# A change to a kernel

A Trainium2 kernel in Tile. Each change is traced through the code before it is run; then its result is given, and at the end why.

## The reference

~~~python
import numpy as np
from scipy.special import erf
def setup_inputs():
    batch, seq, dim = (32, 512, 2048)
    return {'x': np.random.randn(batch, seq, dim).astype(np.float32)}
def reference(x: np.ndarray) -> np.ndarray:
    half_dim = x.shape[-1] // 2
    x1, x2 = (x[..., :half_dim].copy(), x[..., half_dim:].copy())
    gelu_x1 = 0.5 * x1 * (1 + erf(x1 / np.sqrt(2)))
    return (gelu_x1 * x2).astype(np.float32)
import numpy as _np_drawn
_drawn = setup_inputs
def setup_inputs():
    _np_drawn.random.seed(182683824)
    return _drawn()
~~~

## The kernel

This version passes the check below.

~~~python
from contextlib import ExitStack
import concourse.bass as bass
import concourse.tile as tile
from concourse import bass_utils, mybir
from concourse._compat import with_exitstack
GELU = mybir.ActivationFunctionType.Gelu
@with_exitstack
def kernel_body(
    ctx: ExitStack,
    tc: tile.TileContext,
    x: bass.AP,
    out: bass.AP,
):
    nc = tc.nc
    P = nc.NUM_PARTITIONS
    x_flat = x.flatten_outer_dims()
    out_flat = out.flatten_outer_dims()
    n_rows, dim = x_flat.shape
    half = dim // 2
    R = 8
    x_t = x_flat.rearrange("(n p r) d -> n p r d", p=P, r=R)
    o_t = out_flat.rearrange("(n p r) d -> n p r d", p=P, r=R)
    n_tiles = x_t.shape[0]
    x_bufs = [nc.alloc_sbuf_tensor(f"x{k}_tile", [P, R, dim], x.dtype) for k in range(2)]
    o_bufs = [nc.alloc_sbuf_tensor(f"o{k}_tile", [P, R, half], out.dtype) for k in range(2)]
    loaded = [nc.alloc_semaphore(f"loaded{k}") for k in range(2)]
    stored = [nc.alloc_semaphore(f"stored{k}") for k in range(2)]
    gelu_done = nc.alloc_semaphore("gelu_done")
    mul_done = nc.alloc_semaphore("mul_done")
    tail_stored = nc.alloc_semaphore("tail_stored")
    n = {sem.name: 0 for sem in [*loaded, *stored, gelu_done, mul_done, tail_stored]}
    def counted(ins, sem, by):
        ins.then_inc(sem, by)
        n[sem.name] += by
    def load(i, rows, sem):
        counted(
            nc.sync.dma_start(out=x_bufs[i % 2][:, rows, :], in_=x_t[i][:, rows, :]), sem, 16
        )
    def store(queue, i, rows, sem):
        queue.wait_ge(mul_done, n[mul_done.name])
        counted(
            queue.dma_start(out=o_t[i][:, rows, :], in_=o_bufs[i % 2][:, rows, :]), sem, 16
        )
    nc.scalar.preload_act_table(GELU)
    own = nc.sync.dma_start(out=x_bufs[0][:, 0:4, :], in_=x_t[0][:, 0:4, :])
    with tc.tile_critical() as section:
        load(0, slice(4, 8), loaded[0])
        load(1, slice(0, 8), loaded[1])
    tc.declare_no_dep(section, own.ins, reason="it loads other rows")
    tc.close()
    tc.compile()
    for i in range(n_tiles):
        k = i % 2
        last = i == n_tiles - 1
        pieces = i == 0 or last
        steps = ((0, 2), (2, 4), (4, 8)) if pieces else ((0, 5), (5, 8))
        if i >= 2:
            nc.scalar.wait_ge(stored[k], n[stored[k].name])
        for lo, hi in steps:
            rows = slice(lo, hi)
            if lo == (4 if i == 0 else 0):
                nc.scalar.wait_ge(loaded[k], n[loaded[k].name])
            counted(
                nc.scalar.activation(
                    out=o_bufs[k][:, rows, :], in_=x_bufs[k][:, rows, :half], func=GELU
                ),
                gelu_done,
                1,
            )
            nc.vector.wait_ge(gelu_done, n[gelu_done.name])
            counted(
                nc.vector.tensor_mul(
                    out=o_bufs[k][:, rows, :],
                    in0=o_bufs[k][:, rows, :],
                    in1=x_bufs[k][:, rows, half:],
                ),
                mul_done,
                1,
            )
            if pieces and hi % 4 == 0:
                if last:
                    store(nc.sync, i, slice(hi - 4, hi), tail_stored)
                else:
                    store(nc.scalar, i, slice(hi - 4, hi), stored[k])
        if not pieces:
            if i == n_tiles - 2:
                store(nc.sync, i, slice(0, R), tail_stored)
            else:
                store(nc.scalar, i, slice(0, R), stored[k])
        if i + 2 < n_tiles:
            nc.sync.wait_ge(mul_done, n[mul_done.name])
            load(i + 2, slice(0, R), loaded[k])
    nc.scalar.drain()
    for sem in (*loaded, *stored):
        nc.scalar.sem_clear(sem)
    nc.vector.drain()
    nc.vector.sem_clear(gelu_done)
    nc.sync.sem_clear(mul_done)
    nc.sync.wait_ge(tail_stored, n[tail_stored.name]).then_inc(
        tail_stored, -n[tail_stored.name]
    )
_INS = ['x']
_OUTS = [((32, 512, 1024), 'float32')]
def kernel(**inputs):
    import numpy as _np
    import concourse.bacc as _bacc
    import concourse.tile as _tile
    from concourse import mybir as _mybir
    from concourse.bass_utils import run_bass_kernel_spmd as _run
    nc = _bacc.Bacc("TRN2", target_bir_lowering=False, num_devices=1)
    arrays, args = {}, []
    for name in _INS:
        a = _np.ascontiguousarray(inputs[name])
        if a.dtype.kind in "iu":
            a = a.astype(_np.int64)
        arrays[f"in_{name}_dram"] = a
        args.append(nc.dram_tensor(f"in_{name}_dram", a.shape, _mybir.dt.from_np(a.dtype), kind="ExternalInput").ap())
    for i, (shape, dtype) in enumerate(_OUTS):
        dt = _mybir.dt.from_np(_np.dtype(dtype))
        args.append(nc.dram_tensor(f"out_{i}_dram", shape, dt, kind="ExternalOutput").ap())
    with _tile.TileContext(nc) as tc:
        kernel_body(tc, *args)
    r = _run(nc, [arrays], core_ids=[0])
    got = tuple(r.results[0][f"out_{i}_dram"] for i in range(len(_OUTS)))
    return got[0]
~~~

## The check

Each version is built for the chip and then run in the instruction-level simulator with its race detector on. The run must end, and the outputs must be finite and agree with the reference within bounds. A version can fail by a data race, a semaphore race, a deadlock, NaN or inf, wrong values, a read of memory that it has not written, or a refusal by the build. The simulator fills memory that was never written with NaN and refuses most reads of bytes that still belong to an earlier tile. Tile gives a tile its slot at its first write; tiles of one tag take their slots in the order in which the code first writes them, while other ready work may be reordered; a deadlock over slots is found when the kernel is built. The race detector takes semaphore waits and drains, with what follows from them, as order. Queue order serves between TensorE's matmuls and transposes, except in the row-tile case below; on another engine it does not order a compute instruction's write after an earlier compute instruction's read, whatever the distance. It also counts as data races, when nothing orders them, two engines on one PSUM bank and 32-partition quadrant, reads included; two matmuls from different row tiles of one tiling mode into one bank and quadrant; and two Pool instructions in which different Q7 cores both read or both write the same 16 partitions, the cores being counted from each operand's start partition. A wait on an engine's compute instruction covers its earlier compute instructions. Most reads of SBUF or PSUM bytes last written under another tensor's name are refused, padding included.

## Change 1, to the kernel above

~~~diff
--- before.py
+++ after.py
@@ -42,7 +42,7 @@
             queue.dma_start(out=o_t[i][:, rows, :], in_=o_bufs[i % 2][:, rows, :]), sem, 16
         )
     nc.scalar.preload_act_table(GELU)
-    own = nc.sync.dma_start(out=x_bufs[0][:, 0:4, :], in_=x_t[0][:, 0:4, :])
+    own = nc.sync.dma_start(out=o_bufs[0][:, 0:8, :].rearrange("p r d -> p (r d)").rearrange("p (r d) -> p r d", r=4), in_=x_t[0][:, 0:4, :])
     with tc.tile_critical() as section:
         load(0, slice(4, 8), loaded[0])
         load(1, slice(0, 8), loaded[1])
~~~

### Trace

1. The diff has one hunk. `own` keeps its source, `x_t[0][:, 0:4, :]`, of shape [128, 4, 2048]. Its destination moves from `x_bufs[0][:, 0:4, :]` to a regrouped view of `o_bufs[0][:, 0:8, :]`. No semaphore, count, pool tag or loop index changes, and no PSUM is used.

2. Shape of the new operand. `o_bufs[0]` is [128, 8, 1024] fp32, so one row per partition is 8192 elements or 32 KiB. `"p r d -> p (r d)"` gives [128, 8192], legal because the slice covers all 8 rows and is contiguous. `"p (r d) -> p r d"` with `r=4` gives [128, 4, 2048], which equals the source. Partitions stay in dim 0, the later steps stay within 8192 elements of one partition's row, and both dtypes are fp32, so no cast arises on the `nc.sync` queue. The DMA is legal and in bounds. Space is unchanged: 2 x 64 KiB plus 2 x 32 KiB.

3. Does the hand section still order properly against `own`? The section loads `x_bufs[0]` rows 4 to 8 with `loaded[0]` reaching 16, and `x_bufs[1]` rows 0 to 8 with `loaded[1]` reaching 16. `own` now writes `o_bufs[0]`, a different tensor. The two touch disjoint bytes, so `tc.declare_no_dep(section, own.ins, ...)` waives nothing that is needed. What the builder does with a waiver for an edge that may not exist is not printed.

4. Is there a write-after-write race on `o_bufs[0]`? Trip i = 0 issues `nc.scalar.activation(out=o_bufs[k][:, rows, :], ...)` with rows 0:2 and carries no explicit wait for `own`. The instruction comes after `tc.close()`, and Tile's ending is a drain plus an all-engine barrier that covers the instructions it tracked, `own` among them. `own` lies outside the critical section, so Tile owns its completion semaphore. The DMA has therefore landed before any loop instruction starts, and the activation overwriting it is ordered. This question closes on `tc.close()`.

5. Who now writes `x_bufs[0]` rows 0 to 4 before their first read? The writers of `x_bufs[0]` are: `load(0, slice(4, 8), loaded[0])`, which writes rows 4 to 8 only; and `load(i + 2, slice(0, R), loaded[k])` at i = 0, which writes all 8 rows, but is issued after `nc.sync.wait_ge(mul_done, n[mul_done.name])` with `mul_done` at 3, thus after all three steps of trip 0. No other line writes this tensor. Rows 0 to 4 hold nothing in trip 0.

6. Trip 0 by hand: i = 0, k = 0, `pieces` is true, steps are (0,2), (2,4), (4,8). At lo = 0 the test `lo == (4 if i == 0 else 0)` compares 0 with 4, so no wait on `loaded[0]` is issued. The activation at once reads `x_bufs[0][:, 0:2, :1024]`. Those bytes were never written under any name. The simulator's fill there is NaN. The multiply, waiting for `gelu_done` at 1, reads `x_bufs[0][:, 0:2, 1024:]`, unwritten as well. Step (2,4) repeats this with rows 2 to 4. Step (4,8) waits `loaded[0]` >= 16 and is sound.

7. Can the data that `own` brought into `o_bufs[0]` serve? The Gelu writes over `o_bufs[0]` rows 0:2 before anything reads them, and the multiply reads `o_bufs[0]` only after that. The loaded x values are discarded unread.

8. Remaining places. A middle trip, i = 2, waits `stored[0]` at 32 (two half stores) and `loaded[0]` at 32, with all rows of `x_bufs[0]` loaded. The last trips, i = 14 and 15 of 16, use `tail_stored` as before. Counts and clears are untouched, so no semaphore race or hang follows from the hunk.

9. Weighing: the sole fault is certain on every schedule and sits in the first activation of the loop, a read of `x_bufs[0]` rows 0 to 2 that nothing has written. Finite wrong values are excluded in the simulator. The forecast is a failure as a read of never-written memory, with NaN as the nearest alternative label.

Verdict before the run: it reads memory that it has not written, or goes out of bounds (chance of passing: 2 in 100).

### Result

The version read memory that it had not written, or went out of bounds.

~~~text
RuntimeError: Attempt to read data for sbuf tensor x0_tile (id: 6) accessed memory that's uninitialized
~~~

## Trying a fix

Steps 5 and 6 already found this fault. The message names `x0_tile`, which is `x_bufs[0]`; its rows 0 to 4 have no writer before trip 0, because `own` now fills `o_bufs[0]`. A repair must carry those staged rows into `x_bufs[0]` before `tc.close()` ends, leaving the destination of `own` as changed.

~~~diff
--- before.py
+++ after.py
@@ -43,5 +43,7 @@
         )
     nc.scalar.preload_act_table(GELU)
-    own = nc.sync.dma_start(out=o_bufs[0][:, 0:8, :].rearrange("p r d -> p (r d)").rearrange("p (r d) -> p r d", r=4), in_=x_t[0][:, 0:4, :])
+    staged = o_bufs[0][:, 0:8, :].rearrange("p r d -> p (r d)").rearrange("p (r d) -> p r d", r=4)
+    own = nc.sync.dma_start(out=staged, in_=x_t[0][:, 0:4, :])
+    nc.vector.tensor_copy(out=x_bufs[0][:, 0:4, :], in_=staged)
     with tc.tile_critical() as section:
         load(0, slice(4, 8), loaded[0])
~~~

The copy writes exactly rows 0 to 4 of `x_bufs[0]` in fp32. Tile should order it after `own`, and the barrier at `tc.close()` should order it before the first Gelu reads x or overwrites the staging bytes. No hand count or space changes. The risk is an extra edge between the copy and the section over `x_bufs[0]`; placed first, the copy can only delay the section, so no cycle follows. Chance of passing: 88 in 100.

The patched version passed the check.

The run confirms that the patch ends the read of unwritten rows, which cures the fault; the patched version was not run on a chip. "A repair must carry those staged rows into `x_bufs[0]` before `tc.close()` ends" is too strong: a copy after it with hand-written waits could serve. An extra copy is the price, and perhaps the section's overlap with `own`; a waiver naming the copy could restore that, untested.

## Why change 1 failed

The deciding rule is the check's: memory must be written before it is read. In the first kernel the same activation ran under the same condition, without a wait of its own, and was protected by `own` writing rows 0:4 before `tc.close()`.

The message names no instruction; the activation of step (0, 2) is likely the one.

A chip would be harmed too (not run): by the code, rows 0 to 4 of tile 0 never reach the Gelu, so their outputs would come from leftover SBUF bytes.

The trace in hindsight. The forecast was right. Step 5 decided it by listing every writer of `x_bufs[0]`, and step 6 followed the first unguarded read. Recounted: 16384 rows over 1024 per tile give 16 tiles; `mul_done` is 3 after trip 0; trip 2 waits for `stored[0]` at 32 and `loaded[0]` at 32. Step 3 left open what the builder does with the waiver; the result shows that the build accepted it, since the failure is a read. Step 4 rests on what `tc.close()` emits, which is not printed. The failing run does not settle it; the patched version, which relies on the same ordering for the copy and only through the copy for `own`, passed the race detector.

To carry over. When a load's destination is moved to another buffer, list the remaining writers of the old buffer by row and compare them with its first reads, particularly where a read has no wait of its own because that load used to cover it.
